# A change to a kernel

A Trainium2 kernel in Tile. Each change is traced through the code before it is run; then its result is given, and at the end why.

## The inputs

From the reference program:

~~~python
D_MODEL = 2048
BATCH = 1
SEQ = 256
DEPTH = 1
N_MEM = 256
N_MIXERS = 2
EXPAND = 2
INNER = EXPAND * D_MODEL
XA_HEADS = 4
XA_WIDTH = INNER // 4
XA_DIM = XA_WIDTH // XA_HEADS
MIX_WIDTH = INNER - XA_WIDTH
DN_HEAD_DIM = 128
DN_V_HEADS = MIX_WIDTH // DN_HEAD_DIM
DN_QK_HEADS = DN_V_HEADS // 2
DN_QK_WIDTH = DN_QK_HEADS * DN_HEAD_DIM
DN_CONV = 4
DN_CHUNK = 64
DN_MIX_COLS = 2 * DN_QK_WIDTH + MIX_WIDTH + 2 * DN_V_HEADS
DN_PROJ = DN_MIX_COLS + XA_WIDTH + INNER
SB_HEAD_DIM = 128
SB_HEADS = MIX_WIDTH // SB_HEAD_DIM
SB_BLOCK = 128
SB_MIX_COLS = 3 * MIX_WIDTH
SB_PROJ = SB_MIX_COLS + XA_WIDTH + INNER
EPS = 1e-6
D_MIX = D_MODEL
D_POOL = D_MIX // 2
POOL_WINDOWS = (2, 4, 8, 16)
N_POOL_GROUPS = len(POOL_WINDOWS)
POOL_GROUP = D_POOL // N_POOL_GROUPS
D_ATTN = D_MIX - D_POOL
N_HEADS = 8
HEAD_DIM = D_ATTN // N_HEADS
IDX_HEADS = 16
IDX_DIM = 64
INDEXER_SCALE = (IDX_HEADS * IDX_DIM) ** -0.5
MAX_TOPK = 256
Q_BLOCK = 128
N_BUCKETS = 32
MAX_DISTANCE = 128
def setup_inputs(seed=0):
    out = dict(first_inputs(seed))
    for name, value in second_inputs(seed + 1).items():
        if name != "x":
            out[name + "_2"] = value
    return out
def setup_inputs(seed=0):
    import zlib
    import numpy as np
    out = dict(_drawn_inputs(seed))
    spreads = {}
    factors = {'mem_norm_g': 8.0,
     'xa_q_norm_g': 8.0,
     'xa_k_norm_g': 8.0,
     'dn_out_norm_g': 3.756,
     'ln2_b_2': 2.79}
    for name, (base, spread) in spreads.items():
        noise = np.random.default_rng([zlib.crc32(name.encode()), seed]).standard_normal(out[name].shape)
        drawn = base * np.exp(spread * noise) if base else spread * noise
        out[name] = __import__('jax').numpy.asarray(drawn.astype(out[name].dtype))
    for name, factor in factors.items():
        out[name] = (out[name] * factor).astype(out[name].dtype)
    return out
~~~

## The kernel

This version passes the check below. Parts that the changes do not touch are left out, as marked.

~~~python
import math
from contextlib import ExitStack
import numpy as np
import concourse.bass as bass
import concourse.tile as tile
from concourse import mybir
from concourse._compat import with_exitstack
F32 = mybir.dt.float32
F32R = mybir.dt.float32r
U32 = mybir.dt.uint32
I32 = mybir.dt.int32
AF = mybir.ActivationFunctionType
OP = mybir.AluOpType
AX = mybir.AxisListType
PSUM = bass.MemoryType.PSUM
DRAM = bass.MemoryType.DRAM
D = 2048
T = 256
KT = D // 128
NQK = 12
NV = 24
XH = 4
NEG = -1e30
EPS = 1e-6
LN_EPS = 1e-5
ALPHA = 2.0 ** 0.25
GRP = 2
EARLY = 4
KO = list(range(24, 32)) + list(range(24))
FILL = {"x": [12], 0: [0], 1: [1], 2: [2], 3: [3], 4: [13], 5: [14], 6: [15], 9: [4], 10: [5], 11: [6, 7, 8, 9, 10, 11]}
class Stream:
    def __init__(self, nc, act, dve, pool, granules, raw_bufs, split_bufs):
        self.nc, self.act, self.dve, self.src = nc, act, dve, granules
        self.nl = self.ns = self.ng = 0
        self.raw, self.parts = {}, {}
        self.raw_slots = [(pool, f"wraw{n}") for n in range(raw_bufs)]
        self.split_slots = [(pool, f"{n}") for n in range(split_bufs)]
        self.extra, self.until = [], 0
    def lend(self, pool, until):
        n = len(self.raw_slots)
        assert n == len(self.split_slots)
        self.extra, self.until = [(pool, "x")], until // (n * n + n) * (n * n + n)
    def _slots(self, kind, n):
        return kind + self.extra if n < self.until else kind
    def _load(self):
        if self.nl < len(self.src):
            slots = self._slots(self.raw_slots, self.nl)
            pool, name = slots[self.nl % len(slots)]
            t = pool.tile([128, 1024], F32, name="wraw" + name)
            self.nc.sync.dma_start(out=t, in_=self.src[self.nl])
            self.raw[self.nl] = t
            self.nl += 1
    def _split(self):
        if self.ns < len(self.src):
            while self.nl < min(self.ns + len(self._slots(self.raw_slots, self.ns)), len(self.src)):
                self._load()
            r = self.raw.pop(self.ns)
            slots = self._slots(self.split_slots, self.ns)
            pool, name = slots[self.ns % len(slots)]
            h = pool.tile([128, 1024], F32R, name="wh" + name)
            l = pool.tile([128, 1024], F32R, name="wl" + name)
            self.act.activation(out=h, in_=r, func=AF.Copy)
            self.dve.follow("A")
            self.dve.tensor_tensor(out=l, in0=r, in1=h.bitcast(F32), op=OP.subtract)
            self.parts[self.ns] = (h, l)
            self.ns += 1
    def prime(self, n):
        while self.nl < n:
            self._load()
    def next(self):
        while self.ns < min(self.ng + len(self._slots(self.split_slots, self.ns)), len(self.src)):
            self._split()
        p = self.parts.pop(self.ng)
        self.ng += 1
        return p
class Paced:
    def __init__(self, engine, name, clk, price):
        self.engine, self.name, self.clk, self.price = engine, name, clk, price
    def follow(self, other):
        self.clk[self.name] = max(self.clk[self.name], self.clk[other] + 0.1)
    def __getattr__(self, op):
        f = getattr(self.engine, op)
        clk, name = self.clk, self.name
        def call(*a, **kw):
            if "out" in kw:
                clk[name] = max(clk[name], clk["P"]) + self.price(op, kw)
            return f(*a, **kw)
        return call
def _free(ap):
    return int(np.prod(ap.shape[1:]))
def _pe_price(op, kw):
    n = _free(kw["out"])
    return 0.43e-3 * n if kw.get("lhsT", kw["out"]).dtype == F32R else 1.7e-3 * n * (0.5 if op == "transpose" else 1.0)
@with_exitstack
def tile_blocks(ctx, tc, P, out, dbg=None, stop=None):
    nc = tc.nc
    clk = {e: 0.0 for e in "PAVG"}
    pe = Paced(nc.tensor, "P", clk, _pe_price)
    act = Paced(nc.scalar, "A", clk, lambda op, kw: 0.05 if op == "dma_start" else 0.22 + 0.75e-3 * _free(kw["out"]))
    dve = Paced(nc.vector, "V", clk, lambda op, kw: 0.16 + 1.04e-3 * max(
        _free(kw[n]) for n in ("out", "in_", "in_values") if n in kw))
    pool = Paced(nc.gpsimd, "G", clk, lambda op, kw: 1.0 if op == "dma_start" else 0.2 + 2.2e-3 * _free(kw["out"]))
    dbg = dbg or {}
    def ident_act(out, in_, scale=1.0, bias=0.0):
        act.activation(out=out, in_=in_, func=AF.Identity, scale=scale, bias=bias)
    def copy_act(out, in_):
        act.activation(out=out, in_=in_, func=AF.Copy)
    def tt(out, a, b, op):
        dve.tensor_tensor(out=out, in0=a, in1=b, op=op)
    def ts(out, a, s1, s2=None, op0=OP.mult, op1=OP.add):
        if s2 is None:
            dve.tensor_scalar(out=out, in0=a, scalar1=s1, scalar2=None, op0=op0)
        else:
            dve.tensor_scalar(out=out, in0=a, scalar1=s1, scalar2=s2, op0=op0, op1=op1)
    def stt(out, a, s, b, op0, op1, accum=None):
        if accum is None:
            dve.scalar_tensor_tensor(out=out, in0=a, scalar=s, in1=b, op0=op0, op1=op1)
        else:
            dve.scalar_tensor_tensor(out=out, in0=a, scalar=s, in1=b, op0=op0, op1=op1, accum_out=accum)
    ctx.enter_context(tc.manual_schedule())
    const = ctx.enter_context(tc.tile_pool(name="const", bufs=1))
    wpool = ctx.enter_context(tc.tile_pool(name="w", bufs=1))
    psp = ctx.enter_context(tc.tile_pool(name="psp", bufs=1, space=PSUM))
    dram = ctx.enter_context(tc.tile_pool(name="dram", bufs=1, space=DRAM))
# ... lines 125 to 128 left out
    def _take(side):
        s = free.pop(0)
        t = psp.tile([128, 512], F32, name=f"bank{s}")
        held[id(t)] = (s, side, t)
        side_held[0] += side
        return t
    def put(*ts_):
        for t in ts_:
            s, side, _ = held.pop(id(t))
            side_held[0] -= side
            free.append(s)
    def get(n=1):
        while side_held[0] + n > cap[0] or len(free) < n:
            yield
        b = [_take(1) for _ in range(n)]
        return b if n > 1 else b[0]
    def bank():
        n = 0
        while not free:
            pump()
            n += 1
            assert n < 1000
        return _take(0)
# ... lines 152 to 158 left out
    ident = const.tile([128, 128], F32, name="ident")
    pool.memset(ident, 0.0)
    pool.affine_select(out=ident, in_=ident, compare_op=OP.not_equal, fill=1.0, base=0,
                       pattern=[[-1, 128]], channel_multiplier=1)
    tri = const.tile([128, 128], F32, name="tri")
    pool.memset(tri, 1.0)
    pool.affine_select(out=tri, in_=tri, compare_op=OP.is_ge, fill=0.0, base=0,
                       pattern=[[1, 128]], channel_multiplier=-1)
    ones = const.tile([128, 128], F32, name="ones")
    pool.memset(ones, 1.0)
    def rsqrt_dve(y, z, wk):
        ts(wk.bitcast(U32), z.bitcast(U32), 1, None, op0=OP.logical_shift_right)
        ts(y.bitcast(I32), wk.bitcast(I32), -1.0, float(0x5F3759DF))
        for _ in range(3):
            tt(wk, z, y, OP.mult)
            stt(wk, wk, -0.5, y, OP.mult, OP.mult)
            stt(y, wk, 1.5, y, OP.add, OP.mult)
    sides = []
    mark = [0.0]
    def pump(n=1):
        for _ in range(n):
            if clk["P"] == mark[0]:
                clk["P"] += 0.4
            mark[0] = clk["P"]
            for g in list(sides):
                try:
                    next(g)
                except StopIteration:
                    sides.remove(g)
    def after(us):
        t = clk["P"] + us
        while clk["P"] < t:
            yield
    def on(engines="", lat=0.3):
        t = max([clk["P"]] + [clk[e] for e in engines]) + lat
        while clk["P"] < t:
            yield
    def spare(e, us):
        while clk[e] > clk["P"] + us:
            yield
    def wait(n):
        yield from after(n * 1.3)
    def drain(g=None):
        while (g in sides) if g is not None else sides:
            pump()
    def later(done, c, m, pt):
        yield from on()
        keep = done(c, m, pt)
        if hasattr(keep, "send"):
            keep = yield from keep
        if not keep:
            put(pt)
    def wstat(n, xh, xl, nk, done, side=1, pre=None):
        for c0 in range(0, n, 2):
            m = min(2, n - c0)
            pt = bank()
            for c in range(m):
                for g in range(nk // 8):
                    wh, wl = (t.rearrange("p (k e) -> p k e", e=128) for t in ws.next())
                    for k in range(8):
                        kk = g * 8 + k
                        if pre is not None and c0 + c == 0:
                            pre(kk)
                        for i, (a, b) in enumerate(((wh, xh), (wh, xl), (wl, xh))):
                            pe.matmul(out=pt[:, c * 256:(c + 1) * 256], lhsT=a[:, k, :], rhs=b[:, kk, :],
                                      start=(kk == 0 and i == 0), stop=(kk == nk - 1 and i == 2))
                        if k % 2 == 1:
                            pump(side)
            sides.append(later(done, c0, m, pt))
    def wide(n, xh, xl, nk, done, pre=None):
        for c in range(n):
            pts = [bank() for _ in range(4)]
            for kk in range(nk):
                wh, wl = ws.next()
                if pre is not None and c == 0:
                    pre(kk)
                for e in range(8):
                    o = pts[e // 2][:, e % 2 * 256:e % 2 * 256 + 256]
                    for i, (a, b) in enumerate(((wh, xh), (wh, xl), (wl, xh))):
                        pe.matmul(out=o, lhsT=a[:, e * 128:e * 128 + 128], rhs=b[:, kk, :],
                                  start=(kk == 0 and i == 0 and e % 2 == 0),
                                  stop=(kk == nk - 1 and i == 2 and e % 2 == 1))
                    if e % 2 == 1:
                        pump()
            for e in range(4):
                sides.append(later(done, c * 8 + e * 2, 2, pts[e]))
    def xstat(n, xh, xl, nk, done, side=1, pre=None):
        for c in range(n):
            pts = [bank(), bank()]
            for g in range(nk // 2):
                wh, wl = (t.rearrange("p (k e) -> p k e", e=512) for t in ws.next())
                for k in range(2):
# ... lines 251 to 253 left out
                    for m in range(2):
                        sl = slice(m * 128, m * 128 + 128)
                        for i, (a, b) in enumerate(((xh, wh), (xh, wl), (xl, wh))):
                            pe.matmul(out=pts[m], lhsT=a[:, kk, sl], rhs=b[:, k, :],
                                      start=(kk == 0 and i == 0), stop=(kk == nk - 1 and i == 2))
                    pump(side)
            for m in range(2):
                sides.append(later(done, c, m, pts[m]))
    hs = ExitStack()
    ctx.callback(hs.close)
    hp = hs.enter_context(tc.tile_pool(name="hp", bufs=1))
    hh = hp.tile([128, KT, T], F32R, name="hh")
    hl = hp.tile([128, KT, T], F32R, name="hl")
    wx = ExitStack()
    ctx.callback(wx.close)
    ws.lend(wx.enter_context(tc.tile_pool(name="wx", bufs=1)), start.get("w_q", len(granules)))
    b1 = ExitStack()
    ctx.callback(b1.close)
    p1 = b1.enter_context(tc.tile_pool(name="p1", bufs=1))
    y_t = p1.tile([128, 32, T], F32, name="y")
    ssx = p1.tile([128, 2, XH], F32, name="ssx")
    taps = p1.tile([128, 48, 4], F32, name="taps")
    gcols = p1.tile([128, 2 * KT + 5], F32, name="gcols")
    act.dma_start(out=gcols, in_=P["gcols"])
    og = gcols[:, 2 * KT:2 * KT + 1]
    copy_act(ones, ones)
    gqk = p1.tile([128, 2], F32, name="gqk")
    tt(gqk, gcols[:, 2 * KT + 1:2 * KT + 3], gcols[:, 2 * KT + 3:2 * KT + 5], OP.mult)
    pk = ExitStack()
    kvp = pk.enter_context(tc.tile_pool(name="kvp", bufs=1, side="right"))
    mh = kvp.tile([128, KT, T], F32R, name="mh")
    ml = kvp.tile([128, KT, T], F32R, name="ml")
# ... lines 286 to 289 left out
    ssm = kvp.tile([128, 2, 4], F32, name="ssm")
    zm = kvp.tile([128, 2], F32, name="zm")
    rsm = kvp.tile([128, 2], F32, name="rsm")
    wkm = kvp.tile([128, 2], F32, name="wkm")
    def split_mem(k):
        if k in (3, 7):
            act.dma_start(out=mraw[:, k + 5:k + 9, :], in_=P["memT"][:, k + 5:k + 9, :])
        if k < KT:
            g = gcols[:, KT + k:KT + k + 1]
            ident_act(mh[:, k, :], mraw[:, k, :], scale=g)
            dve.follow("A")
            stt(ml[:, k, :], mraw[:, k, :], g, mh[:, k, :].bitcast(F32), OP.mult, OP.subtract)
    state = {"gates": False, "kv": 0, "rsm": False, "h": 0, "prep": 0, "done": 0, "inv": 0, "merged": 0, "kvm": False, "ssx": 0, "xa": 0, "evac": 0}
    def prep_h():
        yield from after(14)
        mtok = [kvp.tile([128, D], F32, name="mtok", tag=("kTm", "xqT")[m]) for m in range(2)]
# ... lines 306 to 310 left out
        for m in range(2):
            for c in range(4):
                sl = mtok[m][:, c * 512:c * 512 + 512]
                act.activation(out=sl, in_=sl, func=AF.Square, accum_out=ssm[:, m, c:c + 1])
                yield from spare("A", 2)
        yield from on("A")
        dve.reduce_sum(out=zm, in_=ssm, axis=AX.X)
        ts(zm, zm, 1.0 / D, EPS)
        rsqrt_dve(rsm, zm, wkm)
        state["rsm"] = True
        sq = [kvp.tile([128, 4, T], F32, name="sq", bufs=2) for _ in range(2)]
# ... lines 322 to 329 left out
        yield from on("V", 2.5)
        ps = yield from get()
        pe.matmul(out=ps[:, :T], lhsT=ones, rhs=sq[0][:, 0, :], start=True, stop=True)
        yield from on()
        zz = kvp.tile([128, T], F32, name="zz")
        rx = kvp.tile([128, T], F32, name="rx")
        wkx = kvp.tile([128, T], F32, name="wkx")
# ... lines 337 to 348 left out
    ktok = kvp.tile([128, 2, 1024], F32, name="ktok")
    kTm = []
    vtok = kvp.tile([128, 2, 1024], F32, name="vtok")
    def kv_done(c, m, pt):
        while not state["rsm"]:
            yield
        yield from on("V")
        dst = ktok if c < 2 else vtok
        ident_act(dst[:, m, (c % 2) * 512:(c % 2) * 512 + 512], pt, scale=rsm[:, m:m + 1])
        if c == 1 and m == 1:
            sides.append(k_norm())
        state["kv"] += 1
    def k_norm():
        kTm.append(kvp.tile([128, 8, T], F32, name="kTm"))
        sqj = kvp.tile([128, 256], F32, name="sqj")
        ssk = kvp.tile([128, 2, XH], F32, name="ssk")
        rk = kvp.tile([128, 2, XH], F32, name="rk")
        wk = kvp.tile([128, 2, XH], F32, name="wk")
# ... lines 367 to 393 left out
    if stop == "kv":
        return
    def bc(ap, shape):
        return ap.to_broadcast(shape)
    gsm = {n: p1.tile([128, NV, 2], F32, name="g_" + n)
           for n in ("g", "beta", "gc", "E", "nE", "dec", "w0", "w1", "w2")}
    adt = p1.tile([128, 2, NV], F32, name="adt")
    act.dma_start(out=adt, in_=bass.AP(tensor=P["adt"].tensor, offset=P["adt"].offset,
                                       ap=[[0, 128], [NV, 2], [1, NV]]))
    gcd = dram.tile([NV * 2, 128], F32, name="gcd")
    def gates(abT):
        yield from on("A")
        ps = yield from get()
# ... lines 407 to 425 left out
        ps = yield from get()
# ... lines 427 to 437 left out
        gct = kvp.tile([48, 128], F32, name="gct")
# ... lines 439 to 444 left out
    def ab_done(c0, m, pt):
        abT = kvp.tile([48, T], F32, name="abT")
        copy_act(abT, pt[:48, :T])
        sides.append(gates(abT))
    def xq_ss(h, sq):
        yield from on("A")
        ps = yield from get()
        for t in range(2):
            for c in range(2):
                pe.matmul(out=ps[:, t:t + 1], lhsT=sq[:, c, t * 128:t * 128 + 128], rhs=ones[:, :1],
                          start=(c == 0), stop=(c == 1))
        yield from on()
        dve.tensor_copy(out=ssx[:, :, h], in_=ps[:, 0:2])
        put(ps)
        state["ssx"] += 1
    def xq_done(c0, m, pt):
        sq = p1.tile([128, 2, T], F32, name="xsq", bufs=2)
        act.activation(out=sq, in_=pt.rearrange("p (c t) -> p c t", c=2), func=AF.Square)
        for c in range(2):
            ident_act(xqT[:, c0 + c, :], pt[:, c * T:(c + 1) * T], scale=gqk[:, c:c + 1])
        sides.append(xq_ss(c0 // 2, sq))
    xdone = set()
    def zx_done(c0, m, pt):
        yv = y_t[:, 24 + c0:26 + c0, :]
        pv = pt.rearrange("p (c t) -> p c t", c=2)
        if c0 in xdone:
            z = p1.tile([128, 2, T], F32, name="xsq", bufs=2)
            act.activation(out=z, in_=pv, func=AF.Silu)
            tt(yv, yv, z, OP.mult)
        else:
            act.activation(out=yv, in_=pv, func=AF.Silu)
        xdone.add(c0)
    rqx = p1.tile([128, 2, XH], F32, name="rqx")
    zqx = p1.tile([128, 2, XH], F32, name="zqx")
    def cross_scale():
        while state["ssx"] < XH or not state["kvm"] or state["kv"] < 8:
            yield
        yield from on("AV")
        ts(ssx, ssx, 1.0 / 256, EPS)
        rsqrt_dve(rqx, ssx, zqx)
        ts(rqx, rqx, 1.0 / 16)
        state["rq"] = True
    def cross(lane):
        for h in range(lane, XH, 4):
# ... lines 489 to 497 left out
            mx = kvp.tile([128, 2], F32, name=f"mx{lane}")
            sm = kvp.tile([128, 2], F32, name=f"smx{lane}")
# ... lines 500 to 532 left out
    def need_h(k):
        while state["h"] <= k:
            pump()
    wide(1, hh, hl, KT, lambda c, m, pt: xq_done(c, m, pt), pre=need_h)
    xqT = kvp.tile([128, 8, T], F32, name="xqT")
# ... lines 538 to 543 left out
    NB = 8
    XD = 8.0
    WD, WA = 3, 2
    dn_stack = ExitStack()
    ctx.callback(dn_stack.close)
    dnp = dn_stack.enter_context(tc.tile_pool(name="dnp", bufs=1, side="right"))
    Xgs = [dnp.tile([128, 4 * GRP, 128], F32, name=f"Xg{n}") for n in range(2)]
    XTgs = [dnp.tile([128, 4 * GRP, 64], F32, name=f"XTg{n}") for n in range(2)]
# ... lines 552 to 554 left out
    HT = {}
    def conv(pt, ch, acc):
        for c in range(2):
            ident_act(acc[:, c, :], pt[:, c * T:(c + 1) * T], scale=taps[:, ch[c], 3:4])
        yield from on("A")
        for c in range(2):
            for s in (1, 2, 3):
                stt(acc[:, c, s:], pt[:, c * T:(c + 1) * T - s], taps[:, ch[c], 3 - s:4 - s], acc[:, c, s:],
                    OP.mult, OP.add)
            yield
        put(pt)
        yield from on("V")
    def head_done(i):
        def f(c0, m, pt):
            cv = dnp.tile([128, 2, T], F32, name="cv", bufs=3)
            if c0 == 0:
                HT[i] = {}
                def qk_side():
                    yield from conv(pt, (i, 12 + i), cv)
                    for t in range(2):
                        HT[i][t] = dnp.tile([128, 2, 128], F32, name=f"qk{t}", bufs=(2, NB)[t])
                        act.activation(out=HT[i][t], in_=cv[:, :, t * 128:t * 128 + 128], func=AF.Silu)
                sides.append(qk_side())
            else:
                HT[i]["vf"] = cv
                def v_side():
                    yield from conv(pt, (24 + 2 * i, 25 + 2 * i), cv)
                    act.activation(out=cv, in_=cv, func=AF.Silu)
                    yield from on("A")
                    state["evac"] = i + 1
                sides.append(v_side())
            return True
# ... lines 587 to 589 left out
    def z_done(i, pt):
# ... lines 591 to 593 left out
        pv = pt.rearrange("p (c t) -> p c t", c=2)
# ... lines 595 to 597 left out
        elif i in odone:
            z = p1.tile([128, 2, T], F32, name="xsq", bufs=2)
        else:
            while state["prep"] < NQK:
                yield
            z = dnp.tile([128, 2, T], F32, name="zl", tag="cv" if i >= NQK - 3 else "gr", bufs=3 if i >= NQK - 3 else 2)
        act.activation(out=z, in_=pv, func=AF.Silu)
        put(pt)
        while i not in odone:
# ... lines 607 to 610 left out
    M = 4 * GRP
    NP = 4 * M
    scr_l = dram.tile([NQK // GRP, M, 4, 32, 32], F32, name="scr_l")
    scr_x = dram.tile([NQK // GRP, M, 4, 8, 4, 32], F32, name="scr_x")
    def gate_rows(i):
        gr = dnp.tile([128, 4, 128], F32, name="gr", bufs=2)
        pool.dma_start(out=gr, in_=bass.AP(tensor=gcd.tensor, offset=gcd.offset + 4 * i * 128,
                                           ap=[[0, 128], [128, 4], [1, 128]]))
        return gr
    def preps():
# ... lines 621 to 623 left out
        for i in range(NQK):
# ... lines 625 to 632 left out
            sq = dnp.tile([128, T], F32, name="sqq", tag="scr")
# ... lines 634 to 645 left out
            sm = {n: dnp.tile([128, 2], F32, name="sm_" + n, bufs=NB) for n in ("zk", "r2", "sk", "wk", "eq")}
            junk = dnp.tile([128, 128], F32, name="junk", tag="scr")
# ... lines 648 to 654 left out
            s = dnp.tile([128, 2, 2], F32, name="s", bufs=NB)
            ds = dnp.tile([128, 2, 1], F32, name="ds", bufs=NB)
# ... lines 657 to 659 left out
            kt = dnp.tile([128, 128], F32, name="kt", bufs=NB)
# ... lines 661 to 676 left out
            lq = dnp.tile([128, 4, 2, 128], F32, name="lq", bufs=NB)
# ... lines 678 to 692 left out
    def inverts():
        for gi in range(NQK // GRP):
            while state["prep"] < (gi + 1) * GRP:
                yield
            Lb = dnp.tile([4 * NP, 32, 32], F32, name="Lb")
            for q in range(4):
                pool.dma_start(out=Lb[q * NP:(q + 1) * NP], in_=scr_l[gi].rearrange("m b j c -> (m b) j c"))
            X = dnp.tile([4 * NP, 8, 32], F32, name="Xs")
            pool.tensor_copy(out=X, in_=eye4)
            yield from on("G", 2.5)
            for j in range(31):
                n, w = j // 4 + 1, 31 - j
                tmp = dnp.tile([4 * NP, 128], F32, name="itmp")
# ... lines 706 to 726 left out
    def merges():
        for gi in range(NQK // GRP):
            while state["inv"] <= gi:
                yield
            yield from merge(gi)
            state["merged"] = gi + 1
    def recurs():
        for gi in range(NQK // GRP):
            while state["merged"] <= gi:
                yield
            for pr in range(0, GRP, 2):
                yield from pair(gi, pr)
    def merge(gi):
        Xg, XTg = Xgs[gi % 2], XTgs[gi % 2]
        heads = range(gi * GRP, gi * GRP + GRP)
        LQ = [HT[h]["lq"][:, a, 1, :] for h in heads for a in range(4)]
# ... lines 743 to 749 left out
        Cb = dnp.tile([128, M, 64], F32, name="Cb")
# ... lines 751 to 765 left out
        C2 = dnp.tile([128, M, 64], F32, name="Cb")
# ... lines 767 to 784 left out
    def pair(gi, pr):
        i0 = gi * GRP + pr
        hs = [HT[i0], HT[i0 + 1]]
        def X(a, v, t):
            return Xgs[gi % 2][:, 4 * (pr + a) + 2 * v + t, :]
        u0 = dnp.tile([128, 2, 2, 128], F32, name="u0", bufs=1)
        u0d = dnp.tile([128, 2, 2, 128], F32, name="u0d", bufs=1)
        S = dnp.tile([128, 2, 2, 128], F32, name="S", bufs=1)
        tq = dnp.tile([128, 2, 2, 128], F32, name="tq", bufs=1)
        ps = yield from get()
# ... lines 795 to 823 left out
        ps = yield from get()
# ... lines 825 to 843 left out
        sso = dnp.tile([128, 2, 4], F32, name="sso", bufs=1)
        rso = dnp.tile([128, 2, 4], F32, name="rso", bufs=1)
        wko = dnp.tile([128, 2, 4], F32, name="wko", bufs=1)
        jk = dnp.tile([128, 128], F32, name="jk", tag="scr")
# ... lines 848 to 878 left out
    eye4 = dnp.tile([4 * NP, 8, 32], F32, name="eye4")
# ... lines 880 to 892 left out
    def split_y(k, n):
        copy_act(n[0], y_t[:, KO[k], :])
        dve.follow("A")
        tt(n[1], y_t[:, KO[k], :], n[0].bitcast(F32), OP.subtract)
    pts = [[bank(), bank()] for _ in range(2)]
    def out_mm(c, k0, k1, yh, yl, pre=None):
        for k in range(k0, k1, 2):
            wh, wl = (t.rearrange("p (k e) -> p k e", e=512) for t in ws.next())
            for kk in range(2):
                if pre is not None:
                    pre(k + kk)
                for m in range(2):
                    sl = slice(m * 128, m * 128 + 128)
                    for i, (a, b) in enumerate(((yh, wh), (yh, wl), (yl, wh))):
                        pe.matmul(out=pts[c % 2][m], lhsT=a[:, k - k0 + kk, sl], rhs=b[:, kk, :],
                                  start=(k + kk == 0 and i == 0), stop=(k + kk == 31 and i == 2))
                pump()
# ... lines 910 to 921 left out
    p2 = p2s.enter_context(tc.tile_pool(name="p2", bufs=1, side="right"))
    x1s = ExitStack()
    ctx.callback(x1s.close)
    x1p = x1s.enter_context(tc.tile_pool(name="x1p", bufs=1))
    x1 = x1p.tile([128, 2, D], F32, name="x1")
    act.dma_start(out=x1, in_=P["x"].rearrange("m p d -> p m d"))
    yh = p2.tile([128, 16, T], F32R, name="yh")
    yl = p2.tile([128, 16, T], F32R, name="yl")
    gh = x1p.tile([128, KT, T], F32R, name="gh")
    gl = x1p.tile([128, KT, T], F32R, name="gl")
    def x1_done(c, m, pt):
        sl = x1[:, m, c * 512:c * 512 + 512]
        tt(sl, sl, pt, OP.add)
        if m == 1:
            sides.append(x1_t(c))
# ... lines 937 to 953 left out
    def need(k):
        while have[0] <= k:
            pump()
# ... lines 957 to 976 left out
    p3 = p3s.enter_context(tc.tile_pool(name="p3", bufs=1, side="right"))
    kiT = p3.tile([128, T], F32, name="kiT")
    wiT = p3.tile([16, T], F32, name="wiT")
    wi = p3.tile([128, 2, 16], F32, name="wi")
# ... lines 981 to 985 left out
    bias = p3.tile([128, 8, T], F32, name="bias")
    lmask = p3.tile([128, 128], F32, name="lmask")
    pool.memset(lmask, 0.0)
    pool.affine_select(out=lmask, in_=lmask, compare_op=OP.is_ge, fill=NEG, base=0,
                       pattern=[[-1, 128]], channel_multiplier=1)
    psc = p3.tile([128, 8], F32, name="psc")
    act.dma_start(out=psc, in_=P["pool_scale"])
    relb = p3.tile([32, 8], F32, name="relb")
    act.dma_start(out=relb, in_=P["rel_bias"])
    hot = p3.tile([32, 384], F32, name="hot", tag="pl", bufs=2)
    act.dma_start(out=hot, in_=P["bucket_hot"])
    inv = p3.tile([128, 16], F32, name="inv")
    pool.iota(inv, pattern=[[1, 16]], base=1, channel_multiplier=0, allow_small_or_imprecise_dtypes=True)
    bias_d = dram.tile([8, 128, 384], F32, name="bias_d")
    st2 = {"idx": False, "sel": [False, False], "qkv": False, "mixed": 0, "ready": [0] * 6}
    def bias_build():
        rb = p3.tile([32, 8, 128], F32, name="rb", tag="pT2")
        dve.tensor_copy(out=rb, in_=bc(relb[:, :, None], [32, 8, 128]))
        yield from on("V")
        for h in range(8):
# ... lines 1006 to 1008 left out
            bt = p1.tile([128, 384], F32, name="bt", tag="xsq", bufs=2)
# ... lines 1010 to 1018 left out
    def idx_done(c0, m, pt):
        c0 += 2
        if c0 < 10:
            copy_act(qiT[:, c0 - 2:c0, :], pt.rearrange("p (c t) -> p c t", c=2))
            if c0 == 8:
                sides.append(select(0))
                sides.append(select(1))
        elif c0 < 18:
            copy_act(qT[:, c0 - 10:c0 - 8, :], pt.rearrange("p (c t) -> p c t", c=2))
        else:
            copy_act(kT[:, c0 - 18:c0 - 16, :], pt.rearrange("p (c t) -> p c t", c=2))
    def ki_done(c0, m, pt):
        copy_act(kiT, pt[:, :T])
        copy_act(wiT, pt[64:80, :T])
        pool.dma_start(out=kiT[64:128, :], in_=kiT[:64, :])
        sides.append(wi_t())
    def wi_t():
        yield from on("A")
        ps = yield from get()
        for t in range(2):
            pe.transpose(out=ps[:, t * 16:t * 16 + 16], in_=wiT[:16, t * 128:t * 128 + 128], identity=ident[:16, :16])
        yield
        ts(wi, ps[:, :32].rearrange("p (t h) -> p t h", t=2), 1.0 / 32)
        put(ps)
        st2["idx"] = True
    SEL = {}
    def select(t):
# ... lines 1046 to 1049 left out
        sc = p3.tile([128, T], F32, name=f"sc{t}")[:, :ns]
        for hp in range(0, 8, 2):
# ... lines 1052 to 1059 left out
            for e in range(2):
                rl = p1.tile([128, 2, T], F32, name="rl", tag="xsq", bufs=2)
# ... lines 1062 to 1077 left out
        m8 = p3.tile([128, 8], F32, name="m8", bufs=2)
# ... lines 1079 to 1086 left out
    def attend(t):
        while t not in SEL or not st2["qkv"]:
# ... lines 1089 to 1092 left out
        L = p3.tile([128, 8, T], F32, name="lg")[:, :, :ns]
# ... lines 1094 to 1103 left out
        mx = p3.tile([128, 8], F32, name="mx8")
        sm = p3.tile([128, 8], F32, name="sm8")
# ... lines 1106 to 1116 left out
        for h4 in range(0, 8, 4):
            pT = p3.tile([128, 4, 2, 128], F32, name="pT2")
# ... lines 1119 to 1138 left out
    def v_done(c, m, pt):
        copy_act(vtk[:, m, c * 512:c * 512 + 512], pt)
        st2["qkv"] = c == 1 and m == 1
    PADW = 16
    pads = [p3.tile([128, 2, PADW + T], F32, name=f"pad{n}") for n in range(3)]
    for n in range(3):
        pool.memset(pads[n], 0.0)
    def pool_done(c0, m, pt):
# ... lines 1147 to 1149 left out
        pw = p3.tile([128, 2, 256], F32, name="pw", bufs=2)
        pool.dma_start(out=pw, in_=P["pool_w"][g])
        R = pads[0]
# ... lines 1153 to 1159 left out
        pl = p3.tile([128, 2, T], F32, name="pl", bufs=2)
# ... lines 1161 to 1167 left out
        ps = yield from get()
# ... lines 1169 to 1186 left out
    def attend_all():
        yield from attend(0)
        yield from attend(1)
# ... lines 1190 to 1196 left out
    lncol = p1.tile([128, 2 * KT], F32, name="lncol", tag="gcols")
    act.dma_start(out=lncol, in_=P["ln1cols"])
    n_d = dram.tile([2, 128, D], F32, name="n_d")
    bst = p1.tile([128, 2, 4, 6], F32, name="bst", tag="taps")
    mv = p3.tile([128, 2, 2], F32, name="mv")
    rs1 = p3.tile([128, 2, 1], F32, name="rs1")
    wk1 = p3.tile([128, 2, 1], F32, name="wk1")
    nm1 = p3.tile([128, 2, 1], F32, name="nm1")
    def o2_done(c, m, pt):
        sl = x1[:, m, c * 512:c * 512 + 512]
        stt(sl, sl, ALPHA, pt, OP.mult, OP.add)
        dve.bn_stats(out=bst[:, m, c, :], in_=sl)
    def need_mix(k):
        while not st2["ready"][k // 2 if k < 8 else 2 + k // 4]:
            pump()
    xstat(4, mxh, mxl, KT, o2_done, pre=need_mix)
    drain()
    for m in range(2):
        dve.bn_aggr(out=mv[:, m, :], in_=bst[:, m])
    ts(mv[:, :, 1:2], mv[:, :, 1:2], LN_EPS, None, op0=OP.add)
    rsqrt_dve(rs1, mv[:, :, 1:2], wk1)
    stt(nm1, mv[:, :, 0:1], -1.0, rs1, OP.mult, OP.mult)
    for c in range(4):
        for m in range(2):
            sl = x1[:, m, c * 512:c * 512 + 512]
            ident_act(sl, sl, scale=rs1[:, m, :], bias=nm1[:, m, :])
    for m in range(2):
        pool.dma_start(out=n_d[m], in_=x1[:, m, :])
    def ln_t(k2):
        if k2 >= 8:
            return
        ps = bank()
# ... lines 1229 to 1233 left out
        hf = p3.tile([128, 2, T], F32, name="pl", bufs=2)
        for a in range(2):
            k = 2 * k2 + a
            sl = ps[:, a * 256:a * 256 + 256]
            ts(hf[:, a, :], sl, lncol[:, k:k + 1], lncol[:, KT + k:KT + k + 1])
        copy_act(hh[:, 2 * k2:2 * k2 + 2, :], hf)
        tt(hl[:, 2 * k2:2 * k2 + 2, :], hf, hh[:, 2 * k2:2 * k2 + 2, :].bitcast(F32), OP.subtract)
        put(ps)
    for k2 in range(2):
# ... lines 1243 to 1254 left out
    gp = gs.enter_context(tc.tile_pool(name="gp", bufs=1, side="right"))
    G = gp.tile([128, 128, T], F32, name="G")
    rs_ = ExitStack()
    ctx.callback(rs_.close)
    rp = rs_.enter_context(tc.tile_pool(name="rp", bufs=1, side="right"))
    pickT = rp.tile([128, 3, T], F32, name="pickT")
    iof = rp.tile([128, 128], F32, name="iof")
    pool.iota(iof, pattern=[[1, 128]], base=0, channel_multiplier=0, allow_small_or_imprecise_dtypes=True)
    def carve(b0, shape, dt=F32):
        n = int(np.prod(shape))
        v = G[:, b0:, :].rearrange("p b t -> p (b t)")[:, :n]
        if dt != F32:
            v = v.bitcast(dt)
        if len(shape) > 1:
            names = "abcde"[:len(shape)]
            v = v.rearrange("p (%s) -> p %s" % (" ".join(names), " ".join(names)),
                            **{names[j]: shape[j] for j in range(1, len(shape))})
        return v
# ... lines 1273 to 1285 left out
    act.dma_start(out=sk, in_=P["sk"])
    st4 = {"q": 0, "t0": 0, "ib": 0}
    def q_done(c0, m, pt):
        copy_act(qp[:, c0:c0 + 2, :], pt.rearrange("p (c t) -> p c t", c=2))
        st4["q"] = c0 // 2 + 1
    def top16(v, ix, src, work):
        dve.max(out=v[:, 0:8], in_=src)
        dve.max_index(out=ix[:, 0:8], in_max=v[:, 0:8], in_values=src)
        dve.match_replace(out=work, in_to_replace=v[:, 0:8], in_values=src, imm_value=-3e38)
        dve.max(out=v[:, 8:16], in_=work)
        dve.max_index(out=ix[:, 8:16], in_max=v[:, 8:16], in_values=work)
    SV = 3
    def route():
        for h in range(8):
            while st4["q"] <= h:
                yield
            ps = yield from get()
            for t in range(2):
                for f in range(2):
                    pe.matmul(out=ps[:, (2 * t + f) * 128:(2 * t + f) * 128 + 128],
                              lhsT=qp[:, 2 * h + f, t * 128:t * 128 + 128], rhs=sk[:, f, :], start=True, stop=True)
            yield
            s = ssb[h % 2]
            copy_act(s, ps.rearrange("p (t f k) -> p t f k", t=2, f=2))
            put(ps)
            yield from on("A")
            for t in range(2):
                for f in range(2):
                    top16(vals[:, t, h, f, :], idxs[:, t, h, f, :], s[:, t, f, :], wrk[:, :128])
                    yield from spare("V", SV)
                tt(cand, bc(vals[:, t, h, 0, :, None], [128, 16, 16]), bc(vals[:, t, h, 1, None, :], [128, 16, 16]), OP.add)
                top16(best[:, t, h, :], pos[:, t, h, :], cand.rearrange("p a b -> p (a b)"), wrk)
                yield from spare("V", SV)
        dve.tensor_copy(out=idf, in_=idxs)
        sm = rp.tile([128, 2, 8], F32, name="smg")
        for t in range(2):
            tt(pk[:, t, 2, :].rearrange("p (h r) -> p h r", h=8), best[:, t], bc(best[:, t, :, 0:1], [128, 8, 16]), OP.subtract)
        act.activation(out=pk[:, :, 2, :], in_=pk[:, :, 2, :], func=AF.Exp)
        pf = pos.rearrange("p t h r -> p t (h r)")
        ts(pab[:, 1].bitcast(U32), pf, 15, None, op0=OP.bitwise_and)
        ts(pf, pf, 4, None, op0=OP.logical_shift_right)
        dve.tensor_copy(out=pab[:, 0], in_=pf)
        yield
        dve.reduce_sum(out=sm, in_=pk[:, :, 2, :].rearrange("p t (h r) -> p t h r", h=8), axis=AX.X)
        dve.reciprocal(out=sm, in_=sm)
        dve.tensor_copy(out=pab[:, 1], in_=pab[:, 1].bitcast(U32))
        for t in range(2):
            g = pk[:, t, 2, :].rearrange("p (h r) -> p h r", h=8)
            tt(g, g, bc(sm[:, t, :, None], [128, 8, 16]), OP.mult)
        yield
        eq4 = eq.rearrange("p (h r) a -> p h r a", h=8)
        for t in range(2):
            for f in range(2):
                tt(eq, bc(iof[:, None, :16], [128, 128, 16]), bc(pab[:, f, t, :, None], [128, 128, 16]), OP.is_equal)
                yield from spare("V", SV)
                tt(eq4, eq4, bc(idf[:, t, :, f, None, :], [128, 8, 16, 16]), OP.mult)
                yield from spare("V", SV)
                dve.reduce_sum(out=pk[:, t, f, :], in_=eq, axis=AX.X)
                yield from spare("V", SV)
        for t in range(2):
            ps = yield from get()
            for j in range(3):
                pe.transpose(out=ps[:, j * 128:j * 128 + 128], in_=pk[:, t, j, :], identity=ident)
            yield
            copy_act(pickT[:, :, t * 128:t * 128 + 128], ps[:, :384].rearrange("p (j t) -> p j t", j=3))
            put(ps)
        yield
        sides.append(gate())
    def gate():
        st4["on"] = True
        for t0 in range(0, T, 4):
            yield from spare("V", SV)
            oj = rp.tile([128, 4, 128], F32, name="oj")
            oi = rp.tile([128, 4, 128], F32, name="oi")
            tt(oj, bc(iof[:, None, :], [128, 4, 128]), bc(pickT[:, 1, t0:t0 + 4, None], [128, 4, 128]), OP.is_equal)
            for a in range(4):
                t = t0 + a
                ts(oi[:, a, :], iof, pickT[:, 0, t:t + 1], pickT[:, 2, t:t + 1], op0=OP.is_equal, op1=OP.mult)
            yield from on("V")
            ps = yield from get()
            for a in range(4):
                pe.matmul(out=ps[:, a * 128:a * 128 + 128], lhsT=oj[:, a, :], rhs=oi[:, a, :], start=True, stop=True)
            yield from on()
            w = ps.rearrange("p (t i) -> p i t", t=4)
            ib = st4["ib"]
            if ib < 128:
                copy_act(G[:, ib:, t0:t0 + 4], w[:, ib:, :])
            if ib:
                g = G[:, :ib, t0:t0 + 4]
                tt(g, w[:, :ib, :], g, OP.mult)
            put(ps)
            st4["t0"] = t0 + 4
    def u_done(c0, m, pt):
        t0 = st4["t0"]
        assert c0 < 82 or "on" in st4
        pv = pt.rearrange("p (c t) -> p c t", c=2)
        g = G[:, c0:c0 + 2, :]
        if t0 == 0:
            act.activation(out=g, in_=pv, func=AF.Gelu)
        else:
            gt = rp.tile([128, 2, T], F32, name="gt")
            act.activation(out=gt, in_=pv, func=AF.Gelu)
            tt(g[:, :, :t0], g[:, :, :t0], gt[:, :, :t0], OP.mult)
            if t0 < T:
                dve.tensor_copy(out=g[:, :, t0:], in_=gt[:, :, t0:])
        st4["ib"] = c0 + 2
    sides.append(route())
    wide(1, hh, hl, KT, lambda c, m, pt: q_done(c + 8, m, pt))
    if stop == "route":
        drain()
        return
    wstat(128, hh, hl, KT, u_done)
    drain()
    rs_.close()
    hs.close()
    ep = ctx.enter_context(tc.tile_pool(name="ep", bufs=1, side="right"))
    vp = ctx.enter_context(tc.tile_pool(name="vp", bufs=1))
    hres = vp.tile([128, 2, D], F32, name="hres")
    row = [vp.tile([128, D], F32, name=f"row{n}") for n in range(2)]
    bst2 = vp.tile([128, 2, 4, 6], F32, name="bst2")
    mv2 = vp.tile([128, 2, 2], F32, name="mv2")
    rs2 = vp.tile([128, 2, 1], F32, name="rs2")
    wk2 = vp.tile([128, 2, 1], F32, name="wk2")
    nm2 = vp.tile([128, 2, 1], F32, name="nm2")
    st5 = {"res": False}
    def residual():
# ... lines 1412 to 1414 left out
        def rowload(src, n):
            pool.dma_start(out=row[n], in_=bass.AP(tensor=P[src].tensor, offset=P[src].offset + n * D, ap=[[0, 128], [1, D]]))
# ... lines 1417 to 1419 left out
        for m in range(2):
            for c in range(4):
                sl = slice(c * 512, c * 512 + 512)
                tt(hres[:, m, sl], hres[:, m, sl], row[0][:, sl], OP.mult)
                yield from spare("V", 3)
                tt(hres[:, m, sl], hres[:, m, sl], row[1][:, sl], OP.add)
                yield from spare("V", 3)
        rowload("ln2rows", 0)
        rowload("ln2rows", 1)
        st5["res"] = True
    def v_sum(n, m, pt):
        if "ffn" in dbg:
            fd = vp.tile([128, 512], F32, name="fd")
            copy_act(fd, pt)
            pool.dma_start(out=dbg["ffn"][:, m, n * 512:n * 512 + 512], in_=fd)
        sl = hres[:, m, n * 512:n * 512 + 512]
        stt(sl, sl, ALPHA, pt, OP.mult, OP.add)
        dve.bn_stats(out=bst2[:, m, n, :], in_=sl)
    HS = {}
    def split_h(i):
        i = i % 128
        a = ep.tile([128, T], F32R, name="eh", bufs=4)
        b = ep.tile([128, T], F32R, name="el", bufs=4)
        copy_act(a, G[:, i, :])
        tt(b, G[:, i, :], a.bitcast(F32), OP.subtract)
        HS[i] = (a, b)
    def v_mm(i, m, acc, e, w):
        for j, (a, b) in enumerate(((e[0], w[0]), (e[0], w[1]), (e[1], w[0]))):
            for n in range(2):
                pe.matmul(out=acc[m][n], lhsT=a[:, m * 128:m * 128 + 128], rhs=b[:, n * 512:n * 512 + 512],
                          start=(i == 0 and j == 0), stop=(i == 127 and j == 2))
    split_h(0)
    split_h(1)
    sides.append(residual())
    for half in range(2):
        acc = [[bank() for _ in range(2)] for _ in range(2)]
        last = []
        for i in range(128):
            if half == 0 or i < 126:
                split_h(i + 2)
            e, w = HS.pop(i), ws.next()
            v_mm(i, 0, acc, e, w)
            if half == 1 and i >= 125:
# ... lines 1463 to 1496 left out
def _wstat(w):
    k, n = w.shape
    return np.ascontiguousarray(
        w.reshape(k // 1024, 8, 128, n // 128, 128).transpose(3, 0, 2, 1, 4)).reshape(-1, 128, 1024)
def _xstat(w):
    k, n = w.shape
    return np.ascontiguousarray(
        w.reshape(k // 256, 2, 128, n // 512, 512).transpose(3, 0, 2, 1, 4)).reshape(-1, 128, 1024)
def _wide(w):
    k, n = w.shape
    return np.ascontiguousarray(w.reshape(k // 128, 128, n // 1024, 1024).transpose(2, 0, 1, 3)).reshape(-1, 128, 1024)
def _cols(v):
    return v.reshape(-1, 128).T
def _featmajor(a):
    return np.ascontiguousarray(a.T.reshape(-1, 128, a.shape[0]).transpose(1, 0, 2))
def _padded(w, n):
    return np.concatenate([w, np.zeros((w.shape[0], n - w.shape[1]), w.dtype)], axis=1)
# ... lines 1514 to 1563 left out
_IN = ("x", "xT", "mem", "memT", "gcols", "taps", "adt", "pool_w", "pool_scale", "rel_bias", "bucket_hot",
       "ln1cols", "ln1rows", "sk", "ln2rows", "w_kv", "w_dn", "w_out", "w_in2", "w_out2", "w_q", "w_u", "w_v")
def kernel(**inputs):
# ... lines 1567 to 1571 left out
    for name in _IN:
        a = packed[name]
        arrays[f"in_{name}"] = a
        aps[name] = nc.dram_tensor(f"in_{name}", a.shape, mybir.dt.from_np(a.dtype), kind="ExternalInput").ap()
    out = nc.dram_tensor("out", (1, T, D), F32, kind="ExternalOutput").ap()
# ... lines 1577 to 1581 left out
~~~

## The check

Each version is built for the chip and then run in the instruction-level simulator with its race detector on. The run must end, and the outputs must be finite and agree with the reference within bounds. A version can fail by a data race, a semaphore race, a deadlock, NaN or inf, wrong values, a read of memory that it has not written, or a refusal by the build. The simulator fills memory that was never written with NaN and refuses most reads of bytes that still belong to an earlier tile. Tile gives a tile its slot at its first write; tiles of one tag take their slots in the order in which the code first writes them, while other ready work may be reordered; a deadlock over slots is found when the kernel is built.

## Change 1, to the kernel above

~~~diff
--- before.py
+++ after.py
@@ -1259,6 +1259,7 @@
     rp = rs_.enter_context(tc.tile_pool(name="rp", bufs=1, side="right"))
     pickT = rp.tile([128, 3, T], F32, name="pickT")
     iof = rp.tile([128, 128], F32, name="iof")
+    ghl = rp.tile([128, 2, T], F32R, name="ghl")
     pool.iota(iof, pattern=[[1, 128]], base=0, channel_multiplier=0, allow_small_or_imprecise_dtypes=True)
     def carve(b0, shape, dt=F32):
         n = int(np.prod(shape))
@@ -1353,27 +1354,41 @@
         sides.append(gate())
     def gate():
         st4["on"] = True
+        copy_act(ghl[:, 0, :], pickT[:, 2, :])
+        yield from on("A")
+        tt(ghl[:, 1, :], pickT[:, 2, :], ghl[:, 0, :].bitcast(F32), OP.subtract)
         for t0 in range(0, T, 4):
             yield from spare("V", SV)
-            oj = rp.tile([128, 4, 128], F32, name="oj")
+            oj = rp.tile([128, 4, 128], F32R, name="oj")
             oi = rp.tile([128, 4, 128], F32, name="oi")
+            wg = rp.tile([128, 128, 4], F32, name="wg")
+            og2 = rp.tile([128, 4, 2, 128], F32R, name="og2")
+            tt(oi, bc(iof[:, None, :], [128, 4, 128]), bc(pickT[:, 0, t0:t0 + 4, None], [128, 4, 128]), OP.is_equal)
             tt(oj, bc(iof[:, None, :], [128, 4, 128]), bc(pickT[:, 1, t0:t0 + 4, None], [128, 4, 128]), OP.is_equal)
+            yield from on("V")
             for a in range(4):
-                t = t0 + a
-                ts(oi[:, a, :], iof, pickT[:, 0, t:t + 1], pickT[:, 2, t:t + 1], op0=OP.is_equal, op1=OP.mult)
-            yield from on("V")
-            ps = yield from get()
+                for p in range(2):
+                    act.activation(out=og2[:, a, p, :], in_=oi[:, a, :], func=AF.Copy,
+                                   scale=ghl[:, p, t0 + a:t0 + a + 1].bitcast(F32))
+                    yield from spare("A", 2)
+            yield from on("A")
+            ps = yield from get(2)
             for a in range(4):
-                pe.matmul(out=ps[:, a * 128:a * 128 + 128], lhsT=oj[:, a, :], rhs=oi[:, a, :], start=True, stop=True)
+                pe.matmul(out=ps[a // 2][:, a % 2 * 256:a % 2 * 256 + 256], lhsT=oj[:, a, :],
+                          rhs=og2[:, a].rearrange("p h i -> p (h i)"), start=True, stop=True)
             yield from on()
-            w = ps.rearrange("p (t i) -> p i t", t=4)
             ib = st4["ib"]
-            if ib < 128:
-                copy_act(G[:, ib:, t0:t0 + 4], w[:, ib:, :])
+            for b in range(2):
+                w = ps[b].rearrange("p (t h i) -> p h i t", t=2, h=2)
+                ta = t0 + 2 * b
+                if ib < 128:
+                    tt(G[:, ib:, ta:ta + 2], w[:, 0, ib:, :], w[:, 1, ib:, :], OP.add)
+                if ib:
+                    tt(wg[:, :ib, 2 * b:2 * b + 2], w[:, 0, :ib, :], w[:, 1, :ib, :], OP.add)
             if ib:
                 g = G[:, :ib, t0:t0 + 4]
-                tt(g, w[:, :ib, :], g, OP.mult)
-            put(ps)
+                tt(g, g, wg[:, :ib, :], OP.mult)
+            put(*ps)
             st4["t0"] = t0 + 4
     def u_done(c0, m, pt):
         t0 = st4["t0"]
~~~

### Trace

**Step 1. The hunks.**
- Hunk 1 adds `ghl`, `[128, 2, T]` F32R in `rp`, 2 KiB per partition.
- Hunk 2, head of `gate`: ScalarE writes `ghl[:, 0, :]` from `pickT[:, 2, :]`, and VectorE writes `ghl[:, 1, :]`.
- Hunk 2, tiles: `oj` becomes F32R. New are `wg` `[128, 128, 4]` F32 (2 KiB) and `og2` `[128, 4, 2, 128]` F32R (4 KiB).
- Hunk 2, producers: `oi` becomes a plain equality mask. Eight activations per trip write `og2[:, a, p, :]` with a scale from `ghl`.
- Hunk 2, PSUM: `get(2)` replaces `get()`. Four matmuls of 256 columns each go to `ps[a // 2]`.
- Hunk 2, evacuation: the `copy_act` and the single multiply become `tt` adds of two slices of `w` into `G` or `wg`, then a multiply with `wg`. `put(*ps)` returns both banks.

**Step 2. Who writes `ghl` before it is read?**
`route` fills `pickT[:, :, t * 128:t * 128 + 128]` for t = 0 and 1, then runs `sides.append(gate())`. So `pickT[:, 2, :]` is complete for all 256 columns.
`copy_act(ghl[:, 0, :], ...)` writes the high half, and the `tt` writes the high half's remainder into `ghl[:, 1, :]`. The first activation comes later, and Tile tracks those dependencies. For t0 = 252, a = 3 the column is 255, inside T = 256. Both halves are written under that name, so this closes.

**Step 3. Masks and split weights.**
`oi` and `oj` are `[128, 4, 128]`. The broadcasts are `iof[:, None, :]` to `[128, 4, 128]` and a four-column slice of `pickT` to the same shape. Both inputs are SBUF tiles starting at partition 0, so the quadrant hazard does not arise.
Zero and one are exact in F32R. The activation computes `scale * in` with func Copy, and `ghl[:, p, t0 + a:t0 + a + 1].bitcast(F32)` is a `[128, 1]` pointer scale, which ScalarE takes. For each trip the loop runs a = 0..3 and p = 0..1, which covers all of `og2` before the matmuls. Nothing is left unwritten.

**Step 4. Are the matmul operands and banks legal?**
`lhsT=oj[:, a, :]` is 128 by 128 F32R. `rhs` is `og2[:, a]` flattened to 256 columns, also F32R, so the pair agrees. The kernel's own weight matmuls use the same operand types.
The outputs are:
- a = 0: `ps[0][:, 0:256]`
- a = 1: `ps[0][:, 256:512]`
- a = 2: `ps[1][:, 0:256]`
- a = 3: `ps[1][:, 256:512]`

Each stays inside one 2 KiB bank. The second `start=True` in a bank clears the bits but not the data, and nothing accumulates afterwards, so the first half survives. This closes on the Trainium skill's PSUM page.

**Step 5. Can `get(2)` hang?**
`get` loops while `side_held[0] + n > cap[0] or len(free) < n`, takes n banks and returns a list. `put(*ps)` pops both. The definitions of `cap` and `free` are left out, so the limit itself cannot be checked. Within the printed code, `gate` holds no bank while asking for two, so it does not block on itself. No deadlock is shown.

**Step 6. Shapes and indices of the evacuation.**
`ps[b].rearrange("p (t h i) -> p h i t", t=2, h=2)` gives i = 128, with strides h 128, i 1 and t 256 elements. Column t * 256 + h * 128 + i matches the layout in step 4.
For b = 0, `ta = t0`. For b = 1, `ta = t0 + 2`. `w[:, 0, ib:, :]` is `[128, 128 - ib, 2]`, the same as `G[:, ib:, ta:ta + 2]`.

With ib = 0, only the `G` branch runs. With a middle value such as ib = 90, 38 blocks go to `G` and 90 to `wg`. With ib = 128, only `wg` is written, over columns 0..1 and 2..3, and then all four columns are read. There is no yield between reading `st4["ib"]` and setting `st4["t0"]`, so `u_done` cannot slip in between. The indices are sound.

**Step 7. Which memories do the adds read?**
The lines are `tt(G[:, ib:, ta:ta + 2], w[:, 0, ib:, :], w[:, 1, ib:, :], OP.add)` and `tt(wg[:, :ib, 2 * b:2 * b + 2], w[:, 0, :ib, :], w[:, 1, :ib, :], OP.add)`. `tt` issues `dve.tensor_tensor(out=out, in0=a, in1=b, op=op)`. Both `in0` and `in1` are views of `ps[b]`, a tile from `psp`, which is PSUM. Is that pair of operands allowed?

The Trainium skill's page on PSUM says that a VectorE instruction may take at most one tensor input from PSUM, and that with two the chip reads the second as zeros without an error. Neither exception there covers this: these are not pointer scalars and not a match-value pair.

The old code met the rule. `copy_act` had one input, and `tt(g, w[:, :ib, :], g, OP.mult)` had one PSUM and one SBUF input. The other printed PSUM uses also have a single PSUM tensor: `tt(sl, sl, pt, OP.add)`, the `stt` in `conv`, and `stt(sl, sl, ALPHA, pt, ...)`.

So at least one illegal instruction is emitted on the first trip whatever ib is: one branch always runs, since ib < 128 or ib > 0. Every trip of the 64 emits at least two of them.

**Step 8. How does the fault show?**
This operand pair, which the hardware does not allow, is likely for the build to refuse. If the build let it through and zeros came back for the second input, the low half of each gate weight would be dropped. `G` would then carry the weight rounded to F32R, a small finite error that may or may not exceed the bounds. Refusal precedes any value.

**Step 9. Space.**
The growth is 2 + 2 + 4 = 8 KiB per partition. `G` takes 128 KiB, and `hh` and `hl` take 32 KiB. The stream's buffer counts are in omitted lines, so the total cannot be formed. Any overflow would also be a build refusal.

**Step 10. Ordering with the other writers of `G`.**
The direct write to `G[:, ib:, ...]` moves from ScalarE to VectorE. `u_done` later multiplies or overwrites those columns according to `t0`, in traced order, and Tile adds the waits between engines. The carved views of `G` are used by `route`, whose last uses precede `gate`. No race appears.

**Step 11. Forecast.**
The split arithmetic, indices, bank use and ordering hold up. The certain fault is step 7: VectorE adds with both tensor inputs in PSUM, on every schedule and on the first trip of `gate`. The likeliest first failure is a refusal when the kernel is built. Wrong values from zeros in the second operand come second, and a space refusal would carry the same letter as the first.

Verdict before the run: the build refuses it (chance of passing: 13 in 100).

### Result

The version was refused by the build.

~~~text
AssertionError: tensor_tensor: in0 and in1 cannot both be in PSUM; an instruction reads at most one non-scalar input from PSUM (copy one to SBUF first)
  line 185, in pump: next(g)
  line 1385, in gate: tt(G[:, ib:, ta:ta + 2], w[:, 0, ib:, :], w[:, 1, ib:, :], OP.add)
  line 109, in tt: dve.tensor_tensor(out=out, in0=a, in1=b, op=op)
  line 87, in call: return f(*a, **kw)
~~~

## Why change 1 failed

Another version passed the same check. Against the failing version (the hunks that bear on the fault; 6 others are left out):

~~~diff
--- before.py
+++ after.py
@@ -1348,48 +1350,74 @@
             for j in range(3):
                 pe.transpose(out=ps[:, j * 128:j * 128 + 128], in_=pk[:, t, j, :], identity=ident)
             yield
-            copy_act(pickT[:, :, t * 128:t * 128 + 128], ps[:, :384].rearrange("p (j t) -> p j t", j=3))
+            sl = slice(t * 128, t * 128 + 128)
+            copy_act(pickT[:, :, sl], ps[:, :256].rearrange("p (j t) -> p j t", j=2))
+            copy_act(ghl[:, 0, sl], ps[:, 256:384])
+            dve.follow("A")
+            tt(ghl[:, 1, sl], ps[:, 256:384], ghl[:, 0, sl].bitcast(F32), OP.subtract)
             put(ps)
         yield
         sides.append(gate())
     def gate():
         st4["on"] = True
-        copy_act(ghl[:, 0, :], pickT[:, 2, :])
-        yield from on("A")
-        tt(ghl[:, 1, :], pickT[:, 2, :], ghl[:, 0, :].bitcast(F32), OP.subtract)
-        for t0 in range(0, T, 4):
-            yield from spare("V", SV)
-            oj = rp.tile([128, 4, 128], F32R, name="oj")
-            oi = rp.tile([128, 4, 128], F32, name="oi")
-            wg = rp.tile([128, 128, 4], F32, name="wg")
-            og2 = rp.tile([128, 4, 2, 128], F32R, name="og2")
-            tt(oi, bc(iof[:, None, :], [128, 4, 128]), bc(pickT[:, 0, t0:t0 + 4, None], [128, 4, 128]), OP.is_equal)
-            tt(oj, bc(iof[:, None, :], [128, 4, 128]), bc(pickT[:, 1, t0:t0 + 4, None], [128, 4, 128]), OP.is_equal)
-            yield from on("V")
-            for a in range(4):
+        GT.append(clk["P"])
+        ohs, sums = {}, {}
+        def one_hots(t0):
+            oi = rp.tile([128, 2, 128], BF16, name="oi", bufs=2)
+            oj = rp.tile([128, 2, 128], F32R, name="oj", bufs=2)
+            sl = slice(t0, t0 + 2)
+            tt(oi, bc(iof[:, None, :], [128, 2, 128]), bc(pickT[:, 0, sl, None], [128, 2, 128]), OP.is_equal)
+            tt(oj, bc(iof[:, None, :], [128, 2, 128]), bc(pickT[:, 1, sl, None], [128, 2, 128]), OP.is_equal)
+            ohs[t0] = oi, oj
+        def gated(t0):
+            og2 = rp.tile([128, 2, 2, 128], F32R, name="og2")
+            for a in range(2):
                 for p in range(2):
-                    act.activation(out=og2[:, a, p, :], in_=oi[:, a, :], func=AF.Copy,
+                    act.activation(out=og2[:, a, p, :], in_=ohs[t0][0][:, a, :], func=AF.Copy,
                                    scale=ghl[:, p, t0 + a:t0 + a + 1].bitcast(F32))
-                    yield from spare("A", 2)
-            yield from on("A")
-            ps = yield from get(2)
-            for a in range(4):
-                pe.matmul(out=ps[a // 2][:, a % 2 * 256:a % 2 * 256 + 256], lhsT=oj[:, a, :],
+            ohs[t0] += (og2,)
+        def into(t0):
+            ps, w, wg = sums.pop(t0)
+            ib = st4["ib"]
+            sl = slice(t0, t0 + 2)
+            if ib < 128:
+                tt(G[:, ib:, sl], wg[:, ib:], w[:, 1, ib:], OP.add)
+            if ib:
+                tt(wg[:, :ib], wg[:, :ib], w[:, 1, :ib], OP.add)
+                tt(G[:, :ib, sl], G[:, :ib, sl], wg[:, :ib], OP.mult)
+            put(ps)
+            st4["t0"] = t0 + 2
+        one_hots(0)
+        one_hots(2)
+        yield from on("V")
+        gated(0)
+        ready = clk["A"], clk["V"]
+        for t0 in range(0, T, 2):
+            while clk["P"] < max(ready) - 0.4:
+                yield
+            t = clk["P"]
+            ps = yield from get()
+            _, oj, og2 = ohs.pop(t0)
+            for a in range(2):
+                pe.matmul(out=ps[:, a * 256:a * 256 + 256], lhsT=oj[:, a, :],
                           rhs=og2[:, a].rearrange("p h i -> p (h i)"), start=True, stop=True)
+            if t0:
+                into(t0 - 2)
             yield from on()
-            ib = st4["ib"]
-            for b in range(2):
-                w = ps[b].rearrange("p (t h i) -> p h i t", t=2, h=2)
-                ta = t0 + 2 * b
-                if ib < 128:
-                    tt(G[:, ib:, ta:ta + 2], w[:, 0, ib:, :], w[:, 1, ib:, :], OP.add)
-                if ib:
-                    tt(wg[:, :ib, 2 * b:2 * b + 2], w[:, 0, :ib, :], w[:, 1, :ib, :], OP.add)
-            if ib:
-                g = G[:, :ib, t0:t0 + 4]
-                tt(g, g, wg[:, :ib, :], OP.mult)
-            put(*ps)
-            st4["t0"] = t0 + 4
+            w = ps.rearrange("p (t h i) -> p h i t", t=2, h=2)
+            wg = rp.tile([128, 128, 2], F32, name="wg", bufs=2)
+            if t0 + 2 < T:
+                gated(t0 + 2)
+                ra = clk["A"]
+            copy_act(wg, w[:, 0])
+            sums[t0] = ps, w, wg
+            if t0 + 4 < T:
+                one_hots(t0 + 4)
+            ready = ra, clk["V"]
+            while clk["P"] < t + TICK:
+                yield
+        into(T - 2)
+        GT.append(clk["P"])
     def u_done(c0, m, pt):
         t0 = st4["t0"]
         assert c0 < 82 or "on" in st4
~~~

The fault is in `gate`. `w = ps[b].rearrange("p (t h i) -> p h i t", t=2, h=2)` is a view of a bank from `psp`, so `w[:, 0, ib:, :]` and `w[:, 1, ib:, :]` are both PSUM. `tt(G[:, ib:, ta:ta + 2], w[:, 0, ib:, :], w[:, 1, ib:, :], OP.add)` passes them to `dve.tensor_tensor` as `in0` and `in1`. The builder asserts that the two "cannot both be in PSUM" and names this line. The `wg` add below it has the same pair, so either value of the `ib` tests emits one. The rule is in the message, and the Trainium skill's PSUM page states it too: a VectorE instruction takes at most one tensor input from PSUM.

The version before obeyed it: `copy_act` read one PSUM view, and `tt(g, w[:, :ib, :], g, OP.mult)` paired PSUM with `G` in SBUF.

In the passing version, `copy_act(wg, w[:, 0])` moves the high half to SBUF through ScalarE. The adds then are `tt(G[:, ib:, sl], wg[:, ib:], w[:, 1, ib:], OP.add)` and `tt(wg[:, :ib], wg[:, :ib], w[:, 1, :ib], OP.add)`, one PSUM input each. That is a cure, since the sum still has both halves. Other edits in that hunk (two columns per trip, `TICK`, one-hots ahead, a BF16 `oi`, `ghl` split in `route`) do not bear on this operand pair. The build refuses change 1's version, so no program exists for it and nothing reaches a chip.

The trace in hindsight. The deciding step is step 7, which traced both inputs of the `tt` adds to `ps[b]` and applied the one-PSUM-input rule. The recounted numbers hold: `ghl` 2 KiB, `wg` 2 KiB, `og2` 4 KiB, 8 KiB of growth, 64 trips with at least two such adds each, 38 and 90 blocks at `ib` = 90. Step 8's refusal by the build was a guess from the rule, as no printed line shows the builder's check; the message settles it. Step 5 and step 9 rested on left-out definitions of `cap`, `free` and the stream buffers, and the result leaves deadlock and space open, not run. Step 10's claim about the carved views also rests partly on left-out lines.

To carry over. When a VectorE two-tensor operation replaces a copy or a mixed PSUM and SBUF operation, trace both inputs to their pools: at most one tensor input may be in PSUM, even when both are slices of one bank.
